# A change to a kernel

A Trainium2 kernel in raw Bass. Each change is traced through the code before it is run; then its result is given, and at the end why.

## The inputs

From the reference program:

~~~python
D_MODEL = 2048
BATCH = 1
SEQ = 512
DEPTH = 1
DEC_BATCH = 8
DEC_SEQ = 1
PAST_LEN = 2048
PAGE_SIZE = 128
MIX_WIDTH = D_MODEL
ATTN_WIDTH = MIX_WIDTH // 2
N_ATTN_HEADS = 8
DV = ATTN_WIDTH // N_ATTN_HEADS
DK = DV // 2
D_INNER = MIX_WIDTH - ATTN_WIDTH
SSM_HEADDIM = 64
N_SSM_HEADS = D_INNER // SSM_HEADDIM
N_GROUPS = 2
HEADS_PER_GROUP = N_SSM_HEADS // N_GROUPS
D_STATE = 128
CONV_W = 4
CONV_DIM = D_INNER + 2 * N_GROUPS * D_STATE
CHUNK = 128
Q_BLOCK = 128
D_FF = 4 * D_MODEL
PLE_DIM = 256
D_PROJ = 3 * ATTN_WIDTH + D_INNER + CONV_DIM + N_SSM_HEADS
NORM_EPS = 1e-6
SUBLN_EPS = 1e-5
kernel_name = "hymba_diffattn_ssd_step"
~~~

The reference program's inputs, by name, type and shape:

~~~text
x_prompt: float32 [1, 512, 2048]
x_sample: float32 [8, 1, 2048]
p_prompt: float32 [1, 1, 512, 256]
p_sample: float32 [1, 8, 1, 256]
cache_k: float32 [1, 160, 128, 8, 128]
cache_v: float32 [1, 160, 128, 8, 128]
page_table: int32 [8, 16]
state_ssm: float32 [1, 8, 16, 64, 128]
state_conv: float32 [1, 8, 3, 1536]
g_mix: float32 [1, 2048]
w_in: float32 [1, 2048, 5648]
lambda_q1: float32 [1, 64]
lambda_k1: float32 [1, 64]
lambda_q2: float32 [1, 64]
lambda_k2: float32 [1, 64]
w_subln: float32 [1, 128]
conv_w: float32 [1, 4, 1536]
conv_b: float32 [1, 1536]
dt_bias: float32 [1, 16]
a_log: float32 [1, 16]
d_skip: float32 [1, 16]
w_ssm_norm: float32 [1, 1024]
w_out: float32 [1, 2048, 2048]
g_ffn: float32 [1, 2048]
w_up: float32 [1, 2048, 8192]
w_down: float32 [1, 8192, 2048]
w_ple: float32 [1, 256, 2048]
w_ple_norm: float32 [1, 2048]
w_ple_gate: float32 [1, 2048, 2048]
g_final: float32 [2048]
~~~

## The kernel

This version passes the check below. Parts that the changes do not touch are left out, as marked.

~~~python
from contextlib import ExitStack
import concourse.bass as bass
from concourse import mybir
F32 = mybir.dt.float32
F32R = mybir.dt.float32r
I32 = mybir.dt.int32
ALU = mybir.AluOpType
ACT = mybir.ActivationFunctionType
AX = mybir.AxisListType.X
P = 128
D_MODEL = 2048
KT = D_MODEL // P
SEQ = 512
NB = 8
T = SEQ + NB
HALF = T // 2
QB = SEQ // P
PAST = 2048
PAGES = PAST // P
POOL = NB * PAGES + NB * PAGES // 4
AW = 1024
NH = 8
DK = 64
SCALE = DK ** -0.5
SLOPES = [2.0 ** -(h + 1) for h in range(NH)]
LAM_INIT = 0.2
NSH = 16
HD = 64
NS = 128
CONV_DIM = 1536
CW = 4
CT = CONV_DIM // P
D_PROJ = 3 * AW + 1024 + CONV_DIM + NSH
D_FF = 4 * D_MODEL
CHUNKS = D_FF // 512
PLE = 256
EPS = 1e-6
EPS_SUB = 1e-5
NEG = -1.0e30
LOW = -3.0e38
TQ, TK, TV, TX = 0, 8, 16, 24
TB_, TC_ = 8, 10
CX = TX
TZ = 16
TY = 8
JOBS = CT + 8
PT = 36
SL_DT = 4 * 22
SL_OUT = SL_DT + 2
SL_MLP = SL_OUT + 32
SL_PLE = SL_MLP + 16 * CHUNKS
SL_GATE = SL_PLE + 8
SL_ALL = SL_GATE + 32
G_DT = 22
G_OUT = 23
G_MLP = G_OUT + 8
G_PLE = G_MLP + 10 * CHUNKS
G_GATE = G_PLE + 8
def at(c, k, i):
    return c if i is None else i * k + c
class Chain:
    def __init__(self, eng, sem):
        self.eng, self.sem, self.n = eng, sem, 0
    def __call__(self, ins):
        ins.then_inc(self.sem, 1)
        self.n = self.n + 1
        self.eng.wait_ge(self.sem, self.n)
def build(nc, d, d_out):
    ctx = ExitStack()
    with ctx:
        base = (nc.sbuf_base + 31) // 32 * 32
        sizes = [("RAW", 8192), ("WH", 8192), ("WL", 8192), ("UH", 33280), ("UL", 33280),
                 ("PJ", PT * T * 4), ("XX", 37376), ("CC", 9216)]
        off, pos = {}, base
        for name, n in sizes:
            off[name] = pos
            pos += n
        def sb(name, shape, dt, where, delta=0):
            return nc.alloc_sbuf_tensor_at(name, [P] + shape, dt, offset=off[where] + delta)[:]
# ... lines 80 to 84 left out
        pj = sb("pj", [PT, T], F32, "PJ")
        cpos = [0]
        def const(name, shape, dt=F32):
            n = 4
            for s in shape:
                n *= s
            t = sb(name, shape, dt, "CC", cpos[0])
            cpos[0] += (n + 31) // 32 * 32
            assert cpos[0] <= 9216, cpos
            return t
        ident = const("ident", [P])
# ... lines 96 to 109 left out
        sums = const("sums", [3, 2])
        ptab = const("ptab", [NB * PAGES], I32)
# ... lines 112 to 118 left out
        cstrow = sb("cstrow", [CONV_DIM], F32, "XX", 17408)
        kpage = sb("kpage", [4, AW], F32, "XX")
        sc = sb("sc", [NB, PAGES + 1, 16], F32, "XX", 16384)
        qbc = sb("qbc", [AW], F32, "XX", 25088)
        zst = sb("zst", [2, T], F32, "XX", 29184)
        qtok1 = sb("qtok1", [AW], F32, "XX", 29184)
        xsg = sb("xsg", [KT, NB], F32, "XX", 24576)
        vpage = sb("vpage", [4, AW], F32, "XX")
        se = sb("se", [3, 2, SEQ], F32, "XX", 25088)
# ... lines 128 to 132 left out
        vstok = sb("vstok", [AW], F32, "UH", 40960)
# ... lines 134 to 136 left out
        wd = sb("wd", [NB, PAGES + 1, NH], F32, "UH", 58368)
# ... lines 138 to 150 left out
        def misc(name, shape):
            n = 4
            for s in shape:
                n *= s
            t = sb(name, shape, F32, "XX", mpos[0])
            mpos[0] += (n + 31) // 32 * 32
            assert mpos[0] <= 37376
            return t
# ... lines 159 to 172 left out
        dl = sb("dl", [2, QB, P], F32, "UH", 57344)
        cd = sb("cd", [2, QB, P], F32, "UH", 61440)
        fst = sb("fst", [8, NS], F32, "UH", 49152)
        zpad = sb("zpad", [2, 8, 120], F32, "XX", 16384)
        wnew = sb("wnew", [64], F32, "XX", 24064)
        oacc = sb("oacc", [AW], F32, "XX", 16384)
        yb = sb("yb", [3, T], F32, "UH", 32768)
        eb = sb("eb", [2, T], F32, "UH", 39008)
        sp5 = [sb(f"sp{i}", [T], F32, "UH", 16384 + 2080 * i) for i in range(5)]
        cs4 = sb("cs4", [CT, NB, 3], F32, "UH", 43168)
        csr = sb("csr", [CT, NB], F32, "UH", 44320)
# ... lines 184 to 198 left out
        ps = ctx.enter_context(nc.psum_tensor("ps", [P, 8, 512], F32))
        G_MIX, G_FFN, G_PLN, G_FIN, G_SSM, G_SUB, G_CB = 0, 16, 32, 48, 64, 72, 73
        q_scr = nc.dram_tensor("q_scr", (NB, AW), F32, kind="Internal").ap()
        z_scr = nc.dram_tensor("z_scr", (8, P, T), F32, kind="Internal").ap()
        bc_scr = nc.dram_tensor("bc_scr", (NB, 4, NS), F32, kind="Internal").ap()
        names = {}
        def sem(name):
            names[name] = ctx.enter_context(nc.semaphore(name))
            return names[name]
        raw_landed = [sem("raw_landed0"), sem("raw_landed1")]
        hi_ready, lo_ready, w_used = sem("hi_ready"), sem("lo_ready"), sem("w_used")
# ... lines 210 to 218 left out
        s_qt, s_qtc, s_qscr, s_qbc = sem("q_turned"), sem("q_rows"), sem("q_stored"), sem("q_spread")
        s_pt = sem("page_table_landed")
        s_kp = [sem(f"k_landed{i}") for i in range(4)]
        s_km, s_kr = sem("k_multiplied"), sem("k_reduced")
# ... lines 223 to 231 left out
        s_dv, s_dp, s_dex = sem("dec_vector_steps"), sem("dec_tensor_steps"), sem("dec_exp")
        s_vp = [sem(f"v_landed{i}") for i in range(4)]
        s_vu, s_wz = sem("v_used"), sem("page_weights_placed")
        s_nv = sem("new_values_added")
        s_dos, s_dor = sem("dec_out_selected"), sem("dec_out_copied")
        s_lam, s_lame = sem("lam_products"), sem("lam_exp")
        a_s, a_b, a_nm, a_e = sem("scores"), sem("biased"), sem("neg_max"), sem("exp_done")
        a_rs, a_e1, a_w, a_t = sem("inv_sum"), sem("second_scaled"), sem("weights"), sem("w_turned")
        a_wt, a_o, a_oc = sem("w_turned_copied"), sem("attn_out"), sem("attn_out_copied")
        c_dv, c_de = sem("conv_dec_sum"), sem("conv_dec_exp")
        c_i, c_v, c_e, c_p, c_m = (sem("conv_first"), sem("conv_sum"), sem("conv_exp"),
                                  sem("conv_plus"), sem("conv_act"))
# ... lines 244 to 272 left out
        block = ctx.enter_context(nc.Block())
        def wcols(w, row, col, rows=512, cols=256):
            return w[bass.ds(row, rows), bass.ds(col, cols)].rearrange("(k p) n -> p k n", p=P)
        w_in, w_out, w_up, w_down = d["w_in"][0], d["w_out"][0], d["w_up"][0], d["w_down"][0]
        w_ple, w_gate = d["w_ple"][0], d["w_ple_gate"][0]
        halves = lambda ap: ap.rearrange("p (h n) -> p h n", h=2)
        GB = [0, 4]
        def bank_view(g, m):
            b = GB[g % 2] + 2 * m
            return ps[:, b:b + 2, 0:HALF]
        def group_view(g):
            b = GB[g % 2]
            return ps[:, b:b + 4, 0:HALF].rearrange("p (m h) n -> p m h n", h=2)
        @block.sync
        def _(sp):
            for q in range(QB):
                sp.dma_start(xt[:, q, :], d["x_prompt"][0, q * P:(q + 1) * P, :]).then_inc(s_x, 16)
            sp.dma_start(xs[0:NB, :], d["x_sample"][:, 0, :]).then_inc(s_xs, 16)
            def load(src, c, per=0, i=None, elems=1024, k=4):
                sp.wait_ge(lo_ready, at(c + 1, per, i))
                dst = raw[:, c % 2, 0:elems].rearrange("p (k n) -> p k n", k=k)
                sp.dma_start(dst, src).then_inc(raw_landed[c % 2], 16)
            def load_in(c, i=None):
                g, k = c // 4, c % 4
                load(wcols(w_in, 512 * k, at(256 * g, 512, i)), c, 8, i)
            def pages(b0, i, j):
                for pg in range(2 * j, 2 * j + 2):
                    idx = sp.value_load(ptab[0:1, bass.ds(at(PAGES * b0 + pg, PAGES, i), 1)],
                                        min_val=0, max_val=POOL - 1)
                    sp.wait_ge(s_kr, at(16 * b0 + pg + 1, 16, i))
                    sp.dma_start(kpage[:, pg % 4, :], d["cache_k"][0][bass.ds(idx, 1)]
                                 .rearrange("o t h d -> (o t) (h d)")).then_inc(s_kp[pg % 4], 16)
            def spread_q(b0, i):
                sp.wait_ge(s_qscr, 16)
                sp.wait_ge(s_km, at(1, 16, i))
                sp.dma_start(qbc, q_scr[bass.ds(at(b0, 1, i), 1), :].to_broadcast([P, AW]))\
                    .then_inc(s_qbc, 16)
            sp.dma_start(ptab[0:1, :], d["page_table"].rearrange("b g -> (b g)").unsqueeze(0)).then_inc(s_pt, 16)
            for c in range(4):
                load_in(c)
            sp.wait_ge(s_pt, 16)
            with sp.Fori(0, 2) as i:
                for j in range(8):
                    load_in(4 + j, i)
            with sp.Fori(0, NB) as i:
                spread_q(0, i)
                for j in range(8):
                    pages(0, i, j)
                    load_in(20 + j, i)
            for c in range(84, SL_DT):
                load_in(c)
            for c in range(2):
                sp.wait_ge(lo_ready, SL_DT + c + 1)
                sp.dma_start(raw[:, c % 2, :].rearrange("p (k n) -> p k n", k=8)[:, :, 0:NSH],
                             wcols(w_in, 1024 * c, D_PROJ - NSH, 1024, NSH)).then_inc(raw_landed[c % 2], 16)
            def load_out(c, i=None):
                g, k = (c - SL_OUT) // 4, (c - SL_OUT) % 4
                load(wcols(w_out, 512 * k, at(256 * g, 256, i)), c, 4, i)
            for c in range(SL_OUT, SL_OUT + 2):
                load_out(c)
            sp.wait_ge(w_used, SL_OUT + 2)
            sp.dma_start(qtok[0:NB, :], q_scr).then_inc(s_qre, 16)
            for c in range(SL_OUT + 2, SL_OUT + 4):
                load_out(c)
            sp.wait_ge(s_kto, NH)
            sp.dma_start(d_out["k_prompt"][0, 0].rearrange("(q p) h d -> p q (h d)", p=P), ktok)\
                .then_inc(s_kst_out, 16)
# ... lines 340 to 353 left out
            sp.dma_start(pj[:, TZ:TZ + 8, :], z_scr.rearrange("t p n -> p t n")).then_inc(z_in, 16)
            sp.wait_ge(s_kr, 4 + NB * PAGES)
            with sp.Fori(0, NB) as i:
                for pg in range(PAGES):
                    idx = sp.value_load(ptab[0:1, bass.ds(at(pg, PAGES, i), 1)], min_val=0, max_val=POOL - 1)
                    sp.wait_ge(s_vu, at(pg + 1, PAGES, i))
                    sp.dma_start(vpage[:, pg % 4, :], d["cache_v"][0][bass.ds(idx, 1)]
                                 .rearrange("o t h d -> (o t) (h d)")).then_inc(s_vp[pg % 4], 16)
            src = d["state_ssm"][0].rearrange("b h p n -> (h p) b n")
            dst = d_out["ssm_sample"][0].rearrange("b h p n -> (h p) b n")
            sp.wait_ge(s_dor, 2)
            for t in range(2):
                sp.dma_start(stt[:, t], src[t * P:(t + 1) * P]).then_inc(g_in[t], 16)
            for t in range(8):
                sp.wait_ge(g_n, t + 1)
                sp.dma_start(dst[t * P:(t + 1) * P], stt[:, t % 2]).then_inc(g_out[t % 2], 16)
                if t < 6:
# ... lines 371 to 390 left out
            def load_up(n, chunk, per_c, per_n, i):
                for j in range(8):
                    g, k = j // 4, j % 4
                    load(wcols(w_up, 512 * k, at(512 * chunk + 256 * g, 512 * per_c, i)), n + j, per_n, i)
            def load_down(n, chunk, per_c, per_n, i):
                for j in range(8):
                    load(wcols(w_down, at(512 * chunk, 512 * per_c, i), 256 * j), n + j, per_n, i)
# ... lines 398 to 423 left out
        def _(act):
            A = act.activation
# ... lines 426 to 445 left out
            def hi(c, per=0, i=None):
                act.wait_ge(raw_landed[c % 2], at(16 * (c // 2 + 1), 8 * per, i))
                act.wait_ge(w_used, at(c + 1, per, i))
                A(wh[:, c % 2], raw[:, c % 2], ACT.Copy).then_inc(hi_ready, 1)
# ... lines 450 to 467 left out
            def hi8(c, i):
                for j in range(8):
                    hi(c + j, 8, i)
# ... lines 471 to 475 left out
            act.wait_ge(s_qtc, 1)
            act.dma_start(q_scr, qtok1[0:NB, :]).then_inc(s_qscr, 16)
            with act.Fori(0, 4) as i:
                hi8(18, i)
# ... lines 480 to 485 left out
                        .then_inc(s_zout, 16)
            with act.Fori(0, 3) as i:
                hi8(66, i)
            hi(SL_OUT)
            hi(SL_OUT + 1)
            for t in range(NH):
                act.wait_ge(s_kt, t + 1)
                A(ktok[:, :, t * P:(t + 1) * P], ps[:, 2 * t % 4, :].rearrange("p (q n) -> p q n", q=QB),
                  ACT.Copy).then_inc(s_kto, 1)
            act.wait_ge(s_rt3, 1)
            A(kstok[0:NB, :].rearrange("p (b n) -> p b n", b=2), ps[0:NB, 4:6, :], ACT.Copy)\
                .then_inc(s_kso, 1)
            act.wait_ge(s_lam, 2)
            A(lams[:, 0:2], lams[:, 0:2], ACT.Exp).then_inc(s_lame, 1)
            act.wait_ge(s_dv, 3)
            A(sc, sc, ACT.Exp, scale=SCALE).then_inc(s_dex, 1)
            UN = NH * QB
            def a_exp(u):
                n = (u % QB + 1) * P
                act.wait_ge(a_nm, u + 1)
                for c in range(2):
                    A(se[:, u % 3, c, 0:n], se[:, u % 3, c, 0:n], ACT.Exp, bias=nmx[:, u % 3, c:c + 1],
                      scale=SCALE, accum_out=sums[:, u % 3, c:c + 1]).then_inc(a_e, 1)
            def a_second(u):
                n = (u % QB + 1) * P
                act.wait_ge(a_rs, u + 1)
                A(se[:, u % 3, 1, 0:n], se[:, u % 3, 1, 0:n], ACT.Copy, scale=rsum[:, u % 3, 1:2])\
                    .then_inc(a_e1, 1)
            def a_wcopy(u):
                h, q = u // QB, u % QB
                act.wait_ge(a_t, u + 1)
                if h >= 2:
                    act.wait_ge(a_o, h - 1)
                else:
                    act.wait_ge(s_kst_out, 16)
                A(wt[:, h % 2, 0:q + 1, q * P:(q + 1) * P],
                  ps[:, 3 + u % 2, 0:(q + 1) * P].rearrange("p (k n) -> p k n", n=P), ACT.Copy)\
                    .then_inc(a_wt, 1)
            def a_out(h):
                act.wait_ge(a_o, h + 1)
                A(pj[:, TQ + h, 0:SEQ], ps[:, 5, :], ACT.Copy).then_inc(a_oc, 1)
            def a_tap(j):
                if j == 0:
                    act.wait_ge(s_out, 16 * 6)
                if j >= 3:
                    act.wait_ge(c_m, j - 2)
                A(yb[:, j % 3, 0:SEQ], pj[:, TX + j, 0:SEQ], ACT.Identity,
                  bias=gcol[:, G_CB + j:G_CB + j + 1],
                  scale=cwcol[:, 3 * CT + j:3 * CT + j + 1]).then_inc(c_i, 1)
            def a_sigmoid(j):
                if j >= 2:
                    act.wait_ge(c_m, j - 1)
                if j < CT:
                    if j == 0:
                        act.wait_ge(s_nv, 1)
                        act.wait_ge(s_out, 16 * 6)
                    act.wait_ge(c_v, j + 1)
                    A(eb[:, j % 2, 0:SEQ], yb[:, j % 3, 0:SEQ], ACT.Exp, scale=-1.0).then_inc(c_e, 1)
                else:
                    if j == CT:
                        act.wait_ge(z_in, 16)
                    A(eb[:, j % 2], pj[:, TZ + j - CT, :], ACT.Exp, scale=-1.0).then_inc(c_e, 1)
            for s in range(UN + 5):
                if 3 <= s < CT + 3:
                    a_tap(s - 3)
                if 5 <= s < JOBS + 5:
                    a_sigmoid(s - 5)
                if s == 4:
                    act.wait_ge(c_dv, 1)
                    A(csr, pj[:, TX:TX + CT, SEQ:T], ACT.Exp, scale=-1.0).then_inc(c_de, 1)
                if s < UN:
                    a_exp(s)
                if 1 <= s <= UN:
                    a_second(s - 1)
                if 3 <= s < UN + 3:
                    a_wcopy(s - 3)
                if s >= 8 and s % QB == 0:
                    a_out((s - 8) // QB)
            act.wait_ge(d_v, 1)
            A(sp5[1][0:NSH], sp5[1][0:NSH], ACT.Exp, scale=-1.0).then_inc(d_s, 1)
            act.wait_ge(s_small, 16 * 16)
            A(hcol[0:NSH, 2:3], hcol[0:NSH, 1:2], ACT.Exp).then_inc(d_s, 1)
            act.wait_ge(d_v, 2)
            A(sp5[3][0:NSH], sp5[2][0:NSH], ACT.Ln).then_inc(d_s, 1)
            act.wait_ge(d_v, 3)
            A(ecat[0:NSH, 0:NB], sp5[4][0:NSH, SEQ:T], ACT.Exp).then_inc(d_s, 1)
            act.wait_ge(e_t, 3)
            A(decb, ps[:, 1, 256:320].rearrange("p (h c) -> p h c", c=QB), ACT.Exp).then_inc(e_dx, 1)
            act.wait_ge(e_c, 4)
            A(dsk, dsk, ACT.Exp).then_inc(e_dx, 1)
            act.wait_ge(e_t, 4)
            A(bcrow[0:NB], ps[0:NB, 5, :].rearrange("p (k n) -> p k n", k=4), ACT.Copy).then_inc(g_bc, 1)
            act.wait_ge(g_bc, 1)
            act.dma_start(bc_scr, bcrow[0:NB]).then_inc(g_bs, 16)
            act.wait_ge(g_bs, 16)
            act.wait_ge(s_vu, 16 * NB + 4)
            for k in range(4):
                act.dma_start(bcb[:, k], bc_scr[:, k].unsqueeze(0).to_broadcast([P, NB, NS]))\
# ... lines 584 to 625 left out
            def square(c, per, i):
                act.wait_ge(h_e, at(c + 1, per, i))
                act.wait_ge(h_a, at(c + 1, per, i))
                src = hT[:, bass.ds(at(2 * c, 2 * per, i), 2), :] if i is not None else hT[:, 2 * c:2 * c + 2, :]
                A(sq, src, ACT.Square).then_inc(h_q, 1)
# ... lines 631 to 641 left out
            def hidden(c, per, i, slot, m):
                act.wait_ge(m_t, at(2 * (c + 1), 2 * per, i))
                act.wait_ge(m_l, at(c + 1, per, i))
                chain(A(sq, tm, ACT.Square))
                A(hh[:, slot, 2 * m:2 * m + 2], sq, ACT.Copy).then_inc(m_q, 1)
            def up(n, c, per_n, per_c, i, slot):
                for m in range(2):
                    for j in range(1, 5):
                        hi(n + 4 * m + j, per_n, i)
                    hidden(c + m, per_c, i, slot, m)
            def down(n, per_n, i):
                for j in range(1, 9):
                    hi(n + j, per_n, i)
# ... lines 655 to 682 left out
            def gate(c, per, i):
                act.wait_ge(x_c, at(c + 1, per, i))
                A(tm, tm, ACT.Exp, scale=-1.0).then_inc(x_e, 1)
            def gate_sq(c, per, i):
                act.wait_ge(x_h, at(c + 2, per, i))
                act.wait_ge(h_a, at(16 + c + 1, per, i))
                src = hT[:, bass.ds(at(2 * c, 2 * per, i), 2), :] if i is not None else hT[:, 2 * c:2 * c + 2, :]
                A(sq, src, ACT.Square).then_inc(h_q, 1)
# ... lines 691 to 709 left out
            for q in range(QB + 1):
                for r in (0, 2):
# ... lines 712 to 714 left out
                    src = ps[:, 2 + u % 6, :] if q < QB else ps[0:NB, 2 + u % 6, :]
                    A(dst, src, ACT.Copy).then_inc(y_c, 1)
        @block.gpsimd
        def _(pool):
# ... lines 719 to 729 left out
            pool.memset(ones, 1.0).then_inc(s_const, 1)
            pool.memset(epsc[:, 0:1], EPS).then_inc(s_const, 1)
            pool.memset(epsc[:, 1:2], EPS_SUB).then_inc(s_const, 1)
            with pool.Fori(0, NB) as i:
                pool.wait_ge(s_qbc, at(16, 16, i))
                for pg in range(PAGES):
                    s = pg % 4
                    pool.wait_ge(s_kp[s], at(16 * (pg // 4 + 1), 4 * PAGES, i))
                    pool.tensor_tensor(kpage[:, s], kpage[:, s], qbc, ALU.mult).then_inc(s_km, 1)
            pool.wait_ge(w_used, SL_OUT + 2)
            pool.iota(dist, pattern=[[1, 896]], base=-384, channel_multiplier=-1,
                      allow_small_or_imprecise_dtypes=True).then_inc(s_dc, 1)
            pool.iota(ddist, pattern=[[P, PAGES]], base=-PAST, channel_multiplier=1,
                      allow_small_or_imprecise_dtypes=True).then_inc(s_dc, 1)
            pool.wait_ge(s_dc, 2)
            pool.affine_select(out=dist, in_=dist, compare_op=ALU.is_ge, fill=NEG, base=384,
                               pattern=[[-1, 896]], channel_multiplier=1).then_inc(s_dc, 1)
            for h in range(NH):
                pool.tensor_scalar(dbias[:, :, 2 * h:2 * h + 2],
                                   ddist.unsqueeze(2).to_broadcast([P, PAGES, 2]),
                                   SLOPES[h] / SCALE, 1.0, ALU.mult, ALU.mult).then_inc(s_dc, 1)
            pool.memset(sc[:, :, PAGES, :], NEG).then_inc(s_dc, 1)
            for j in range(JOBS):
                n = SEQ if j < CT else T
                pool.wait_ge(c_e, j + 1)
                pool.tensor_scalar(eb[:, j % 2, 0:n], eb[:, j % 2, 0:n], 3.0e38, 1.0, ALU.min, ALU.add)\
                    .then_inc(c_p, 1)
            for c in range(QB):
                pool.wait_ge(e_xd, 8)
                pool.wait_ge(e_dx, 2)
# ... lines 760 to 799 left out
            def add_squares(c, per, i):
                pool.wait_ge(h_q, at(c + 1, per, i))
                step(pool.tensor_tensor(acc, acc, sq[:, 0], ALU.add))
                ins = pool.tensor_tensor(acc, acc, sq[:, 1], ALU.add)
                ins.then_inc(h_a, 1)
                pool.wait_ge(h_a, at(c + 2, per, i))
# ... lines 806 to 829 left out
        def _(pe):
# ... lines 831 to 880 left out
            def group(n, g, per_n, per_g, i):
                pe.wait_ge(group_free, at(g + 1, per_g, i))
                for j in range(4):
                    slab(n + j, per_n, i, [(k, uh[:, 4 * j + k], ul[:, 4 * j + k]) for k in range(4)], 2,
                         j == 0, j == 3, GB[g % 2], 256)
# ... lines 886 to 928 left out
            UN = NH * QB
            def scores(u):
                h, q = u // QB, u % QB
                n = (q + 1) * P
                for c in range(2):
                    j = 2 * u + c
                    if j >= 3:
                        pe.wait_ge(a_b, j - 2)
                    mm(ps[:, j % 3, 0:n], pj[64 * c:64 * c + 64, TQ + h, q * P:(q + 1) * P],
                       pj[64 * c:64 * c + 64, TK + h, 0:n], start=True, stop=True).then_inc(a_s, 1)
            def turn(u):
                q = u % QB
                pe.wait_ge(a_w, u + 1)
                if u >= 2:
                    pe.wait_ge(a_wt, u - 1)
                for k in range(q + 1):
                    last = pe.transpose(ps[:, 3 + u % 2, k * P:(k + 1) * P],
                                        se[:, u % 3, 0, k * P:(k + 1) * P], ident)
                last.then_inc(a_t, 1)
            def values(h):
                pe.wait_ge(a_wt, 4 * (h + 1))
                if h >= 1:
                    pe.wait_ge(a_oc, h)
                for k in range(QB):
                    last = mm(ps[:, 5, k * P:SEQ], vtok[:, k, h * P:(h + 1) * P],
                              wt[:, h % 2, k, k * P:SEQ], start=(k == 0), stop=(k == QB - 1))
                last.then_inc(a_o, 1)
            def page_values(n):
                b = n // PAGES
                if n % 8 == 0:
                    pe.wait_ge(s_wz, n // 8 + 2)
                pe.wait_ge(s_vp[n % 4], 16 * (n // 4 + 1))
                w_ = zpad[:, n // 8 % 2, n % 8, 56 - 8 * b:120 - 8 * b]
                for f in range(2):
                    last = mm(ps[0:64, 6 + f, :], w_, vpage[:, n % 4, f * 512:(f + 1) * 512],
                              start=False, stop=(n == NB * PAGES - 1))
                last.then_inc(s_vu, 1)
            pe.wait_ge(s_wz, 1)
            for f in range(2):
                last = mm(ps[0:64, 6 + f, :], wnew[0:NB, :], vstok[0:NB, f * 512:(f + 1) * 512],
                          start=True, stop=False)
            last.then_inc(s_nv, 1)
            pe.wait_ge(s_vso, 2)
            for s in range(UN + 5):
                if s < UN:
                    scores(s)
                if 2 <= s < UN + 2:
                    turn(s - 2)
                if s >= 7 and s % QB == 3:
                    values(s // QB - 1)
                for n in range(4 * s, min(4 * s + 4, NB * PAGES)):
                    page_values(n)
            pe.wait_ge(s_dor, 1)
            for h in range(NH):
                last = mm(ps[:, 7, NB * h:NB * (h + 1)], oacc[0:64, h * P:(h + 1) * P], ident[0:64, h:64:NH],
                          start=True, stop=True)
            last.then_inc(s_dos, 1)
            pe.wait_ge(d_v, 4)
            pe.wait_ge(a_oc, NH)
# ... lines 988 to 1001 left out
            last.then_inc(e_t, 1)
            pe.wait_ge(c_m, CT)
            for k in range(4):
                last = pe.transpose(ps[0:NB, 5, k * P:(k + 1) * P], pj[:, CX + 8 + k, SEQ:T], ident)
# ... lines 1006 to 1038 left out
            def spread(h):
                if h >= 2:
                    pe.wait_ge(f_c, h - 1)
                    pe.wait_ge(f_d, h - 1)
                mm(ps[:, 4 + h % 2, :], ident[0:NSH, h:h + 1].to_broadcast([NSH, P]), acs[0:NSH, :],
                   start=True, stop=True).then_inc(f_a, 1)
# ... lines 1045 to 1078 left out
            def out_slab(g, j):
                slab(SL_OUT + 4 * g + j, 0, None, [(k, uh[:, 4 * j + k], ul[:, 4 * j + k]) for k in range(4)],
                     2, j == 0, j == 3, GB[(G_OUT + g) % 2], 256)
# ... lines 1082 to 1133 left out
            def norm_sum(g_free, n):
                pe.wait_ge(group_free, g_free)
                for f in range(2):
                    last = mm(ps[:, f, 0:HALF], ones, acc[:, f * HALF:(f + 1) * HALF], start=True, stop=True)
                last.then_inc(h_s, 1)
# ... lines 1139 to 1142 left out
            def up(n, g, per_n, per_g, i, first=False):
                group(n, g, per_n, per_g, i)
                if first:
                    pe.wait_ge(h_rt, 1)
                group(n + 4, g + 1, per_n, per_g, i)
            def down(n, g, per_n, per_g, i, slot, c, per_c):
                pe.wait_ge(m_l, at(2 * c + 3, 2 * per_c, i))
                for j in range(8):
                    pe.wait_ge(group_free, at(g + j + 1, per_g, i))
                    slab(n + j, per_n, i, [(k, hh[:, slot, k], hl[:, slot, k]) for k in range(4)], 2,
                         True, True, GB[(g + j) % 2], 256)
# ... lines 1154 to 1201 left out
        def _(dve):
# ... lines 1203 to 1206 left out
            def lo(c, per=0, i=None):
                dve.wait_ge(hi_ready, at(c + 1, per, i))
                tt(wl[:, c % 2], raw[:, c % 2], wh[:, c % 2].bitcast(F32), ALU.subtract).then_inc(lo_ready, 1)
# ... lines 1210 to 1241 left out
            def evac(g, per, i, dst):
                dve.wait_ge(w_used, at(4 * (g + 1) + 2, 4 * per, i))
                tt(dst.rearrange("p m (h n) -> p m h n", h=2), group_view(g), r_b, ALU.mult)\
                    .then_inc(group_free, 1)
            def keys(b0, i, j):
                for pg in range(2 * j, 2 * j + 2):
                    dve.wait_ge(s_km, at(16 * b0 + pg + 2, 16, i))
                    dve.tensor_reduce(sc[:, bass.ds(at(b0, 1, i), 1), pg, :],
                                      kpage[:, pg % 4].rearrange("p (c n) -> p c n", n=DK).unsqueeze(1),
                                      AX, ALU.add).then_inc(s_kr, 1)
            def tiles(c, k, i):
                return pj[:, bass.ds(at(c, k, i), 2), :]
# ... lines 1254 to 1264 left out
            with dve.Fori(0, 2) as i:
                for j in range(8):
                    lo(50 + j, 8, i)
                    keys(4, i, j)
                    if j % 4 == 3:
# ... lines 1270 to 1272 left out
                        else:
                            dve.wait_ge(s_zout, at(32, 32, i))
                        dve.wait_ge(w_used, at(4 * (12 + m + 1) + 2, 8, i))
                        tt(zst.rearrange("p m (h n) -> p m h n", h=2), group_view(m), r_b, ALU.mult)\
                            .then_inc(s_zst, 1)
# ... lines 1278 to 1286 left out
                lo(82 + j)
                if j % 4 == 3:
                    evac(20 + j // 4, 0, None, pj[:, 32 + 2 * (j // 4):34 + 2 * (j // 4), :])
            lo(SL_OUT)
            lo(SL_OUT + 1)
            dve.wait_ge(w_used, SL_OUT + 2)
            tt(halves(dtt[0:NSH]), ps[0:NSH, 0:2, 0:HALF], halves(rstd[0:NSH]), ALU.mult).then_inc(group_free, 1)
            for t in range(NH):
# ... lines 1295 to 1314 left out
            dve.wait_ge(s_dc, 12)
            dve.wait_ge(s_kr, 4 + NB * PAGES)
            scf = sc.rearrange("p b g c -> p b (g c)")
            link(tt(scf[:, :, 0:256], scf[:, :, 0:256],
# ... lines 1319 to 1341 left out
            UN = NH * QB
# ... lines 1343 to 1357 left out
            def inverse(u):
                dve.wait_ge(a_e, 2 * u + 2)
                link(dve.reciprocal(rsum[:, u % 3, :], sums[:, u % 3, :]))
                ts(rsum[:, u % 3, 1:2], rsum[:, u % 3, 1:2], lams[:, 3:4], None, ALU.mult).then_inc(a_rs, 1)
            def weights(u):
                n = (u % QB + 1) * P
                dve.wait_ge(a_e1, u + 1)
                stt_(se[:, u % 3, 0, 0:n], se[:, u % 3, 0, 0:n], rsum[:, u % 3, 0:1], se[:, u % 3, 1, 0:n],
                     ALU.mult, ALU.add).then_inc(a_w, 1)
            def place(n):
                if n >= 2:
                    dve.wait_ge(s_vu, 4 + 8 * (n - 1))
                dve.tensor_copy(zpad[:, n % 2, :, 56:64], wd[:, n // 2, 8 * (n % 2):8 * (n % 2) + 8, :])\
                    .then_inc(s_wz, 1)
            link(dve.memset(zpad, 0.0))
            dve.tensor_copy(wnew[0:NB].rearrange("p (b h) -> p b h", h=NH), wd[0:NB, :, PAGES, :])\
                .then_inc(s_wz, 1)
            place(0)
            def taps(j):
                dve.wait_ge(c_i, j + 1)
                for k in (2, 1, 0):
                    back = 3 - k
                    y_ = yb[:, j % 3, back:SEQ]
                    ins = stt_(y_, pj[:, TX + j, 0:SEQ - back], cwcol[:, k * CT + j:k * CT + j + 1], y_,
                               ALU.mult, ALU.add)
                    if k:
                        link(ins)
                    else:
                        ins.then_inc(c_v, 1)
            def silu(j):
                dve.wait_ge(c_p, j + 1)
                n = SEQ if j < CT else T
                e_ = eb[:, j % 2, 0:n]
                link(dve.reciprocal(e_, e_))
                if j < CT:
                    tt(pj[:, TX + j, 0:SEQ], yb[:, j % 3, 0:SEQ], e_, ALU.mult).then_inc(c_m, 1)
                else:
                    z_ = pj[:, TZ + j - CT, :]
                    tt(z_, z_, e_, ALU.mult).then_inc(c_m, 1)
            cw = cwcol.rearrange("p (j t) -> p t j", t=CT)
            xnew = pj[:, TX:TX + CT, SEQ:T]
            for s in range(UN + 2):
# ... lines 1400 to 1402 left out
                    inverse(s - 1)
                if s >= 2:
                    weights(s - 2)
                if s % 2 == 0 and s // 2 + 1 < 2 * NB:
                    place(s // 2 + 1)
                if s == 3:
                    dve.wait_ge(s_out, 16 * 6)
                    dve.wait_ge(s_nv, 1)
                    link(tt(cs4, cst.rearrange("p t (b j) -> p t b j", j=3),
                            cw[:, :, 0:3].unsqueeze(2).to_broadcast([P, CT, NB, 3]), ALU.mult))
                    link(dve.tensor_reduce(csr, cs4, AX, ALU.add))
                    link(tt(csr, csr, gcol[:, G_CB:G_CB + CT].unsqueeze(2).to_broadcast([P, CT, NB]), ALU.add))
                    link(tt(xnew, xnew, cw[:, :, 3:4].to_broadcast([P, CT, NB]), ALU.mult))
                    tt(xnew, xnew, csr, ALU.add).then_inc(c_dv, 1)
                if s == 5:
                    dve.wait_ge(c_de, 1)
                    link(ts(csr, csr, 3.0e38, 1.0, ALU.min, ALU.add))
                    link(dve.reciprocal(csr, csr))
# ... lines 1421 to 1423 left out
                if 6 <= s < JOBS + 6:
                    silu(s - 6)
            dve.wait_ge(s_vu, 4 + NB * PAGES)
            dve.tensor_copy(oacc[0:64, :].rearrange("p (f n) -> p f n", f=2), ps[0:64, 6:8, :]).then_inc(s_dor, 1)
            dve.wait_ge(s_dos, 1)
            dve.wait_ge(a_oc, NH)
            dve.tensor_copy(pj[:, TQ:TQ + NH, SEQ:T],
                            ps[:, 7, 0:64].rearrange("p (h b) -> p h b", h=NH)).then_inc(s_dor, 1)
            X, E, U, L, M = [v[0:NSH] for v in sp5]
            link(ts(X, dtt[0:NSH], hcol[0:NSH, 0:1], None, ALU.add))
            stt_(E, X, -1.0, X, ALU.mult, ALU.max).then_inc(d_v, 1)
            dve.wait_ge(d_s, 2)
# ... lines 1436 to 1553 left out
            def relu(n, g, c, per_n, per_c, i):
                dve.wait_ge(w_used, at(n, per_n, i))
                for m in range(2):
                    stt_(halves(tm[:, m]), bank_view(g, m), 0.0, halves(rstd), ALU.max, ALU.mult)\
                        .then_inc(m_t, 1)
                dve.wait_ge(m_t, at(2 * c + 2, 2 * per_c, i))
                dve.sem_inc(group_free, 1)
            def hidden_lo(c, per_c, i, slot, m):
                dve.wait_ge(m_q, at(c + 1, per_c, i))
                tt(hl[:, slot, 2 * m:2 * m + 2], sq, hh[:, slot, 2 * m:2 * m + 2].bitcast(F32), ALU.subtract)\
                    .then_inc(m_l, 1)
            def up(n, g, c, per_n, per_c, i, slot):
                for m in range(2):
                    for j in range(1, 4):
                        lo(n + 4 * m + j, per_n, i)
                    relu(n + 4 * m + 4, g + m, c + m, per_n, per_c, i)
                    lo(n + 4 * m + 4, per_n, i)
                    hidden_lo(c + m, per_c, i, slot, m)
            def down_add(n, g, j, per_n, i):
                dve.wait_ge(w_used, at(n + j + 1, per_n, i))
                x_ = hT[:, 2 * j:2 * j + 2].rearrange("p m (h n) -> p m h n", h=2)
                tt(x_, x_, group_view(g + j), ALU.add).then_inc(group_free, 1)
            def down(n, g, per_n, i):
                for j in range(8):
                    down_add(n, g, j, per_n, i)
                    lo(n + j + 1, per_n, i)
# ... lines 1580 to 1617 left out
            def gate(c, per, i):
                dve.wait_ge(w_used, at(SL_GATE + 4 * (c + 1) + 2, 4 * per, i))
                dve.wait_ge(x_h, at(c + 1, per, i))
                ts(tm.rearrange("p m (h n) -> p m h n", h=2), group_view(G_GATE + c), -87.0, None, ALU.max)\
                    .then_inc(x_c, 1)
                dve.wait_ge(x_c, at(c + 1, per, i))
                dve.sem_inc(group_free, 1)
                dve.wait_ge(x_p, at(c + 1, per, i))
                dve.reciprocal(tm, tm).then_inc(x_r, 1)
            def gate_add(c, per, i):
                dve.wait_ge(x_m, at(c + 1, per, i))
                x_ = hT[:, bass.ds(at(2 * c, 2 * per, i), 2), :] if i is not None else hT[:, 2 * c:2 * c + 2, :]
                tt(x_, x_, tm, ALU.add).then_inc(x_h, 1)
# ... lines 1631 to 1658 left out
INPUTS = ["x_prompt", "x_sample", "p_prompt", "p_sample", "cache_k", "cache_v", "page_table", "state_ssm",
# ... lines 1660 to 1662 left out
OUTPUTS = [("y_prompt", (1, SEQ, D_MODEL)), ("y_sample", (NB, 1, D_MODEL)),
# ... lines 1664 to 1667 left out
def kernel(**inputs):
# ... lines 1669 to 1673 left out
    for name in INPUTS:
        a = np.ascontiguousarray(inputs[name])
        arrays[f"in_{name}"] = a
        ins[name] = nc.dram_tensor(f"in_{name}", a.shape, mybir.dt.from_np(a.dtype), kind="ExternalInput").ap()
    for name, shape in OUTPUTS:
        outs[name] = nc.dram_tensor(f"out_{name}", shape, F32, kind="ExternalOutput").ap()
# ... lines 1680 to 1683 left out
~~~

## The check

Each version is built for the chip and then run in the instruction-level simulator with its race detector on. The run must end, and the outputs must be finite and agree with the reference within bounds. A version can fail by a data race, a semaphore race, a deadlock, NaN or inf, wrong values, a read of memory that it has not written, or a refusal by the build. The simulator fills memory that was never written with NaN and refuses most reads of bytes that still belong to an earlier tile.

## Change 1, to the kernel above

~~~diff
--- before.py
+++ after.py
@@ -70,7 +70,7 @@
     with ctx:
         base = (nc.sbuf_base + 31) // 32 * 32
         sizes = [("RAW", 8192), ("WH", 8192), ("WL", 8192), ("UH", 33280), ("UL", 33280),
-                 ("PJ", PT * T * 4), ("XX", 37376), ("CC", 9216)]
+                 ("PJ", PT * T * 4), ("XX", 37504), ("CC", 9216)]
         off, pos = {}, base
         for name, n in sizes:
             off[name] = pos
@@ -119,9 +119,9 @@
         cstrow = sb("cstrow", [CONV_DIM], F32, "XX", 17408)
         kpage = sb("kpage", [4, AW], F32, "XX")
         sc = sb("sc", [NB, PAGES + 1, 16], F32, "XX", 16384)
-        qbc = sb("qbc", [AW], F32, "XX", 25088)
-        zst = sb("zst", [2, T], F32, "XX", 29184)
-        qtok1 = sb("qtok1", [AW], F32, "XX", 29184)
+        qbc = sb("qbc", [2, AW], F32, "XX", 25088)
+        zst = sb("zst", [2, T], F32, "XX", 33280)
+        qtok1 = sb("qtok1", [AW], F32, "XX", 33280)
         xsg = sb("xsg", [KT, NB], F32, "XX", 24576)
         vpage = sb("vpage", [4, AW], F32, "XX")
         se = sb("se", [3, 2, SEQ], F32, "XX", 25088)
@@ -173,8 +173,10 @@
         dl = sb("dl", [2, QB, P], F32, "UH", 57344)
         cd = sb("cd", [2, QB, P], F32, "UH", 61440)
         fst = sb("fst", [8, NS], F32, "UH", 49152)
-        zpad = sb("zpad", [2, 8, 120], F32, "XX", 16384)
-        wnew = sb("wnew", [64], F32, "XX", 24064)
+        vlo = sb("vlo", [4, AW], F32R, "XX")
+        vhi = sb("vhi", [4, AW], F32R, "WH")
+        zpad = sb("zpad", [2, 4, 184], F32R, "XX", 16384)
+        wnew = sb("wnew", [P], F32, "XX", 22272)
         oacc = sb("oacc", [AW], F32, "XX", 16384)
         yb = sb("yb", [3, T], F32, "UH", 32768)
         eb = sb("eb", [2, T], F32, "UH", 39008)
@@ -232,7 +234,7 @@
         s_dv, s_dp, s_dex = sem("dec_vector_steps"), sem("dec_tensor_steps"), sem("dec_exp")
         s_vp = [sem(f"v_landed{i}") for i in range(4)]
         s_vu, s_wz = sem("v_used"), sem("page_weights_placed")
-        s_nv = sem("new_values_added")
+        s_nv, s_vh, s_vl = sem("new_values_added"), sem("v_hi"), sem("v_lo")
         s_dos, s_dor = sem("dec_out_selected"), sem("dec_out_copied")
         s_lam, s_lame = sem("lam_products"), sem("lam_exp")
         a_s, a_b, a_nm, a_e = sem("scores"), sem("biased"), sem("neg_max"), sem("exp_done")
@@ -292,20 +294,19 @@
                 sp.wait_ge(lo_ready, at(c + 1, per, i))
                 dst = raw[:, c % 2, 0:elems].rearrange("p (k n) -> p k n", k=k)
                 sp.dma_start(dst, src).then_inc(raw_landed[c % 2], 16)
-            def load_in(c, i=None):
+            def load_in(c, i=None, per=8):
                 g, k = c // 4, c % 4
-                load(wcols(w_in, 512 * k, at(256 * g, 512, i)), c, 8, i)
-            def pages(b0, i, j):
-                for pg in range(2 * j, 2 * j + 2):
-                    idx = sp.value_load(ptab[0:1, bass.ds(at(PAGES * b0 + pg, PAGES, i), 1)],
-                                        min_val=0, max_val=POOL - 1)
-                    sp.wait_ge(s_kr, at(16 * b0 + pg + 1, 16, i))
+                load(wcols(w_in, 512 * k, at(256 * g, 64 * per, i)), c, per, i)
+            def pages(c, i):
+                for pg in range(2 * c, 2 * c + 2):
+                    idx = sp.value_load(ptab[0:1, bass.ds(at(pg, 32, i), 1)], min_val=0, max_val=POOL - 1)
+                    sp.wait_ge(s_kr, at(pg + 1, 32, i))
                     sp.dma_start(kpage[:, pg % 4, :], d["cache_k"][0][bass.ds(idx, 1)]
                                  .rearrange("o t h d -> (o t) (h d)")).then_inc(s_kp[pg % 4], 16)
-            def spread_q(b0, i):
-                sp.wait_ge(s_qscr, 16)
-                sp.wait_ge(s_km, at(1, 16, i))
-                sp.dma_start(qbc, q_scr[bass.ds(at(b0, 1, i), 1), :].to_broadcast([P, AW]))\
+            def spread_q(b, i):
+                if b:
+                    sp.wait_ge(s_km, at(16 * (b - 1) + 1, 32, i))
+                sp.dma_start(qbc[:, b % 2], q_scr[bass.ds(at(b, 2, i), 1), :].to_broadcast([P, AW]))\
                     .then_inc(s_qbc, 16)
             sp.dma_start(ptab[0:1, :], d["page_table"].rearrange("b g -> (b g)").unsqueeze(0)).then_inc(s_pt, 16)
             for c in range(4):
@@ -314,11 +315,21 @@
             with sp.Fori(0, 2) as i:
                 for j in range(8):
                     load_in(4 + j, i)
-            with sp.Fori(0, NB) as i:
-                spread_q(0, i)
-                for j in range(8):
-                    pages(0, i, j)
-                    load_in(20 + j, i)
+            sp.wait_ge(s_qscr, 16)
+            spread_q(0, None)
+            pages(0, None)
+            with sp.Fori(0, 3) as i:
+                for j in range(16):
+                    if j % 8 == 4:
+                        spread_q(j // 8 + 1, i)
+                    pages(j + 1, i)
+                    load_in(20 + j, i, 16)
+            for j in range(48, 64):
+                if j == 52:
+                    spread_q(7, None)
+                if j < 63:
+                    pages(j + 1, None)
+                load_in(20 + j)
             for c in range(84, SL_DT):
                 load_in(c)
             for c in range(2):
@@ -332,8 +343,6 @@
                 load_out(c)
             sp.wait_ge(w_used, SL_OUT + 2)
             sp.dma_start(qtok[0:NB, :], q_scr).then_inc(s_qre, 16)
-            for c in range(SL_OUT + 2, SL_OUT + 4):
-                load_out(c)
             sp.wait_ge(s_kto, NH)
             sp.dma_start(d_out["k_prompt"][0, 0].rearrange("(q p) h d -> p q (h d)", p=P), ktok)\
                 .then_inc(s_kst_out, 16)
@@ -364,6 +373,8 @@
             sp.wait_ge(s_dor, 2)
             for t in range(2):
                 sp.dma_start(stt[:, t], src[t * P:(t + 1) * P]).then_inc(g_in[t], 16)
+            for c in range(SL_OUT + 2, SL_OUT + 4):
+                load_out(c)
             for t in range(8):
                 sp.wait_ge(g_n, t + 1)
                 sp.dma_start(dst[t * P:(t + 1) * P], stt[:, t % 2]).then_inc(g_out[t % 2], 16)
@@ -486,8 +497,6 @@
                         .then_inc(s_zout, 16)
             with act.Fori(0, 3) as i:
                 hi8(66, i)
-            hi(SL_OUT)
-            hi(SL_OUT + 1)
             for t in range(NH):
                 act.wait_ge(s_kt, t + 1)
                 A(ktok[:, :, t * P:(t + 1) * P], ps[:, 2 * t % 4, :].rearrange("p (q n) -> p q n", q=QB),
@@ -545,7 +554,14 @@
                     if j == CT:
                         act.wait_ge(z_in, 16)
                     A(eb[:, j % 2], pj[:, TZ + j - CT, :], ACT.Exp, scale=-1.0).then_inc(c_e, 1)
+            def a_page(n):
+                if n < NB * PAGES:
+                    act.wait_ge(s_vp[n % 4], 16 * (n // 4 + 1))
+                    act.wait_ge(s_vu, n + 1)
+                    A(vhi[:, n % 4], vpage[:, n % 4], ACT.Copy).then_inc(s_vh, 1)
+            act.wait_ge(w_used, SL_OUT + 2)
             for s in range(UN + 5):
+                a_page(4 * s)
                 if 3 <= s < CT + 3:
                     a_tap(s - 3)
                 if 5 <= s < JOBS + 5:
@@ -553,14 +569,20 @@
                 if s == 4:
                     act.wait_ge(c_dv, 1)
                     A(csr, pj[:, TX:TX + CT, SEQ:T], ACT.Exp, scale=-1.0).then_inc(c_de, 1)
+                a_page(4 * s + 1)
                 if s < UN:
                     a_exp(s)
+                a_page(4 * s + 2)
                 if 1 <= s <= UN:
                     a_second(s - 1)
                 if 3 <= s < UN + 3:
                     a_wcopy(s - 3)
+                a_page(4 * s + 3)
                 if s >= 8 and s % QB == 0:
                     a_out((s - 8) // QB)
+            act.wait_ge(s_vu, 4 + NB * PAGES)
+            hi(SL_OUT)
+            hi(SL_OUT + 1)
             act.wait_ge(d_v, 1)
             A(sp5[1][0:NSH], sp5[1][0:NSH], ACT.Exp, scale=-1.0).then_inc(d_s, 1)
             act.wait_ge(s_small, 16 * 16)
@@ -730,12 +752,13 @@
             pool.memset(ones, 1.0).then_inc(s_const, 1)
             pool.memset(epsc[:, 0:1], EPS).then_inc(s_const, 1)
             pool.memset(epsc[:, 1:2], EPS_SUB).then_inc(s_const, 1)
-            with pool.Fori(0, NB) as i:
-                pool.wait_ge(s_qbc, at(16, 16, i))
-                for pg in range(PAGES):
-                    s = pg % 4
-                    pool.wait_ge(s_kp[s], at(16 * (pg // 4 + 1), 4 * PAGES, i))
-                    pool.tensor_tensor(kpage[:, s], kpage[:, s], qbc, ALU.mult).then_inc(s_km, 1)
+            with pool.Fori(0, NB // 2) as i:
+                for b in range(2):
+                    pool.wait_ge(s_qbc, at(16 * (b + 1), 32, i))
+                    for pg in range(PAGES * b, PAGES * (b + 1)):
+                        s = pg % 4
+                        pool.wait_ge(s_kp[s], at(16 * (pg // 4 + 1), 8 * PAGES, i))
+                        pool.tensor_tensor(kpage[:, s], kpage[:, s], qbc[:, b], ALU.mult).then_inc(s_km, 1)
             pool.wait_ge(w_used, SL_OUT + 2)
             pool.iota(dist, pattern=[[1, 896]], base=-384, channel_multiplier=-1,
                       allow_small_or_imprecise_dtypes=True).then_inc(s_dc, 1)
@@ -749,11 +772,17 @@
                                    ddist.unsqueeze(2).to_broadcast([P, PAGES, 2]),
                                    SLOPES[h] / SCALE, 1.0, ALU.mult, ALU.mult).then_inc(s_dc, 1)
             pool.memset(sc[:, :, PAGES, :], NEG).then_inc(s_dc, 1)
-            for j in range(JOBS):
-                n = SEQ if j < CT else T
-                pool.wait_ge(c_e, j + 1)
-                pool.tensor_scalar(eb[:, j % 2, 0:n], eb[:, j % 2, 0:n], 3.0e38, 1.0, ALU.min, ALU.add)\
-                    .then_inc(c_p, 1)
+            for s in range(NH * QB):
+                for n in range(4 * s, 4 * s + 4):
+                    pool.wait_ge(s_vh, n + 1)
+                    pool.tensor_tensor(vlo[:, n % 4], vpage[:, n % 4], vhi[:, n % 4].bitcast(F32), ALU.subtract)\
+                        .then_inc(s_vl, 1)
+                    j = s - 5
+                    if n % 4 == 1 and 0 <= j < JOBS:
+                        m = SEQ if j < CT else T
+                        pool.wait_ge(c_e, j + 1)
+                        pool.tensor_scalar(eb[:, j % 2, 0:m], eb[:, j % 2, 0:m], 3.0e38, 1.0, ALU.min, ALU.add)\
+                            .then_inc(c_p, 1)
             for c in range(QB):
                 pool.wait_ge(e_xd, 8)
                 pool.wait_ge(e_dx, 2)
@@ -955,33 +984,38 @@
                 last.then_inc(a_o, 1)
             def page_values(n):
                 b = n // PAGES
-                if n % 8 == 0:
-                    pe.wait_ge(s_wz, n // 8 + 2)
-                pe.wait_ge(s_vp[n % 4], 16 * (n // 4 + 1))
-                w_ = zpad[:, n // 8 % 2, n % 8, 56 - 8 * b:120 - 8 * b]
-                for f in range(2):
-                    last = mm(ps[0:64, 6 + f, :], w_, vpage[:, n % 4, f * 512:(f + 1) * 512],
-                              start=False, stop=(n == NB * PAGES - 1))
+                if n % 4 == 0:
+                    pe.wait_ge(s_wz, n // 4 + 2)
+                pe.wait_ge(s_vl, n + 1)
+                w_ = zpad[:, n // 4 % 2, n % 4, 56 - 8 * b:184 - 8 * b]
+                for v, en in ((vhi, False), (vlo, n == NB * PAGES - 1)):
+                    for f in range(2):
+                        last = mm(ps[:, 6 + f, :], w_, v[:, n % 4, f * 512:(f + 1) * 512], start=False, stop=en)
                 last.then_inc(s_vu, 1)
             pe.wait_ge(s_wz, 1)
             for f in range(2):
-                last = mm(ps[0:64, 6 + f, :], wnew[0:NB, :], vstok[0:NB, f * 512:(f + 1) * 512],
+                last = mm(ps[:, 6 + f, :], wnew[0:NB, :], vstok[0:NB, f * 512:(f + 1) * 512],
                           start=True, stop=False)
             last.then_inc(s_nv, 1)
             pe.wait_ge(s_vso, 2)
             for s in range(UN + 5):
+                pages = iter(range(4 * s, min(4 * s + 4, NB * PAGES)))
                 if s < UN:
                     scores(s)
+                    page_values(next(pages))
                 if 2 <= s < UN + 2:
                     turn(s - 2)
+                if s < UN:
+                    page_values(next(pages))
                 if s >= 7 and s % QB == 3:
                     values(s // QB - 1)
-                for n in range(4 * s, min(4 * s + 4, NB * PAGES)):
+                for n in pages:
                     page_values(n)
             pe.wait_ge(s_dor, 1)
             for h in range(NH):
-                last = mm(ps[:, 7, NB * h:NB * (h + 1)], oacc[0:64, h * P:(h + 1) * P], ident[0:64, h:64:NH],
-                          start=True, stop=True)
+                for r0 in (0, 64):
+                    last = mm(ps[:, 7, NB * h:NB * (h + 1)], oacc[r0:r0 + 64, h * P:(h + 1) * P],
+                              ident[r0:r0 + 64, r0 + h:r0 + 64:NH], start=(r0 == 0), stop=(r0 == 64))
             last.then_inc(s_dos, 1)
             pe.wait_ge(d_v, 4)
             pe.wait_ge(a_oc, NH)
@@ -1287,8 +1321,6 @@
                 lo(82 + j)
                 if j % 4 == 3:
                     evac(20 + j // 4, 0, None, pj[:, 32 + 2 * (j // 4):34 + 2 * (j // 4), :])
-            lo(SL_OUT)
-            lo(SL_OUT + 1)
             dve.wait_ge(w_used, SL_OUT + 2)
             tt(halves(dtt[0:NSH]), ps[0:NSH, 0:2, 0:HALF], halves(rstd[0:NSH]), ALU.mult).then_inc(group_free, 1)
             for t in range(NH):
@@ -1366,11 +1398,14 @@
                      ALU.mult, ALU.add).then_inc(a_w, 1)
             def place(n):
                 if n >= 2:
-                    dve.wait_ge(s_vu, 4 + 8 * (n - 1))
-                dve.tensor_copy(zpad[:, n % 2, :, 56:64], wd[:, n // 2, 8 * (n % 2):8 * (n % 2) + 8, :])\
-                    .then_inc(s_wz, 1)
-            link(dve.memset(zpad, 0.0))
-            dve.tensor_copy(wnew[0:NB].rearrange("p (b h) -> p b h", h=NH), wd[0:NB, :, PAGES, :])\
+                    dve.wait_ge(s_vu, 4 + 4 * (n - 1))
+                b, p0 = n // 4, 4 * (n % 4)
+                w_, z_ = wd[:, b, p0:p0 + 4, :], zpad[:, n % 2]
+                link(dve.tensor_copy(z_[:, :, 56:64], w_))
+                tt(z_[:, :, 120:128], w_, z_[:, :, 56:64].bitcast(F32), ALU.subtract).then_inc(s_wz, 1)
+            link(dve.memset(zpad.bitcast(F32), 0.0))
+            link(dve.memset(wnew[0:NB], 0.0))
+            dve.tensor_copy(wnew[0:NB, 0:64].rearrange("p (b h) -> p b h", h=NH), wd[0:NB, :, PAGES, :])\
                 .then_inc(s_wz, 1)
             place(0)
             def taps(j):
@@ -1403,8 +1438,8 @@
                     inverse(s - 1)
                 if s >= 2:
                     weights(s - 2)
-                if s % 2 == 0 and s // 2 + 1 < 2 * NB:
-                    place(s // 2 + 1)
+                if s + 1 < 4 * NB:
+                    place(s + 1)
                 if s == 3:
                     dve.wait_ge(s_out, 16 * 6)
                     dve.wait_ge(s_nv, 1)
@@ -1424,11 +1459,13 @@
                 if 6 <= s < JOBS + 6:
                     silu(s - 6)
             dve.wait_ge(s_vu, 4 + NB * PAGES)
-            dve.tensor_copy(oacc[0:64, :].rearrange("p (f n) -> p f n", f=2), ps[0:64, 6:8, :]).then_inc(s_dor, 1)
+            dve.tensor_copy(oacc.rearrange("p (f n) -> p f n", f=2), ps[:, 6:8, :]).then_inc(s_dor, 1)
             dve.wait_ge(s_dos, 1)
             dve.wait_ge(a_oc, NH)
             dve.tensor_copy(pj[:, TQ:TQ + NH, SEQ:T],
                             ps[:, 7, 0:64].rearrange("p (h b) -> p h b", h=NH)).then_inc(s_dor, 1)
+            lo(SL_OUT)
+            lo(SL_OUT + 1)
             X, E, U, L, M = [v[0:NSH] for v in sp5]
             link(ts(X, dtt[0:NSH], hcol[0:NSH, 0:1], None, ALU.add))
             stt_(E, X, -1.0, X, ALU.mult, ALU.max).then_inc(d_v, 1)
~~~

### Trace

1. The hunks, in order.
- `sizes`: XX 37376 to 37504.
- `qbc` becomes [2, AW]; `zst` and `qtok1` move to XX+33280.
- `vlo` (F32R) at XX+0, `vhi` at WH+0, `zpad` [2,4,184] F32R, `wnew` [128] at XX+22272.
- New semaphores `s_vh`, `s_vl`.
- SP: `load_in` takes `per`; `pages` and `spread_q` are rewritten; prologue, `Fori(0, 3)` of 16 steps, unrolled tail.
- SP: loads SL_OUT+2 and +3 move behind the `s_dor` wait.
- ACT: `hi(SL_OUT)` and +1 move after attention; `a_page` is added.
- Pool: `Fori(0, NB // 2)` over two `qbc` halves; the `vlo` subtraction is interleaved with the `c_p` jobs.
- PE: page values with M=128, hi and lo, banks 6-7; pages spread over the step; selection uses two row halves into bank 7.
- DVE: `place` per four pages; `oacc` on 128 partitions; `lo(SL_OUT)` and +1 moved.

2. Space. PJ is 36*520*4 = 74880. The sum is 3*8192 + 2*33280 + 74880 + 37504 + 9216 = 212736. Against 208 KiB = 212992 that leaves 256 bytes for `base`, where the old sum left 384. The value of `nc.sbuf_base` is not printed, so a small risk stays. In XX: `qbc` 25088..33280, `qtok1` 33280..37376, `zst` 33280..37440, under 37504. `zpad` is 2*4*184*4 = 5888, ending at 22272, where `wnew` starts and runs to 22784. `vhi` is 16384 bytes and covers WH and WL exactly. Hidden XX tensors beyond 33344 (lines 138 to 172) cannot be compared.

3. Input slabs. `at(256 * g, 64 * per, i)` with per 16 steps 1024 columns for four groups, which is right. The loop gives c = 20..67, the tail 68..83, then 84..87. Wait `lo_ready >= c+1+16i` keeps its form.

4. K pages. `pages(0, None)` gives 0,1. Trip i=0 gives 2..33, i=2 gives 66..97, and the tail j=48..62 gives 98..127. Each exactly once. Is there a cycle with DVE? At step J, SP needs `s_kr >= 2J+4`; with the initial 4 implied by `4 + NB * PAGES`, this means pages 0..2J-1 reduced, the work of `keys` J-1. That needs slab 18+J-1 and pages 2J-1, both issued earlier. The left-out DVE loop is only partly printed, but `lo(50 + j)` with `keys(4, ...)` fits this pairing. No cycle.

5. Query rows. Rows 1,2 / 3,4 / 5,6 come in the loop, 7 at j=52. `spread_q(2)` at i=0 waits `s_km >= 17`; with the initial 1 that is pages 0..15, the last readers of `qbc[:, 0]`. Can row b+1's DMA fill row b's count on `s_qbc`? Row 1 is issued at j=4 after `pages(4)`, whose page 9 waited `s_kr >= 10`, so page 5 was reduced and Pool had passed `s_qbc >= 16`. Row 2 is issued after page 25 waited `s_kr >= 26`, so page 21 was reduced and Pool had passed 32. Row 7: page 105 waited 106, so page 101 was reduced, in block 6. Never two in flight. `qbc[:, 1]` lies over the old `qtok1` place, but `qtok1` has moved and `s_qscr >= 16` precedes anyway.

6. V page n=5. SP loads slot 1 after `s_vu >= 6`, page 1 used. ACT waits `s_vp[1] >= 32` and `s_vu >= 6`, writes `vhi[:, 1]`. Pool waits `s_vh >= 6` and subtracts in place, since `vlo` and `vpage` share bytes at equal element positions. PE waits `s_vl >= 6`, reads both, increments `s_vu`. Page 9's DMA waits 10, page 5 used. Pool lacks a wait on `s_vp`, but `s_vh` carries it.

7. WH and WL before the first page. `act.wait_ge(w_used, SL_OUT + 2)`, with the initial 2, means slab SL_OUT-1 is used. The SL_OUT slabs no longer sit there. Afterwards `act.wait_ge(s_vu, 4 + NB * PAGES)` precedes `hi(SL_OUT)`, and DVE has the same wait before `lo(SL_OUT)`. Both orders close.

8. Moved slabs. SP waits `s_dor >= 2`, then SL_OUT+2 waits for `lo(SL_OUT)`. DVE reaches it right after the second `s_dor` increment and needs `hi(SL_OUT)`, which needs only landed raw data and `s_vu`. `load_out` of SL_OUT and +1 still precedes. No engine in that chain waits for the later loads.

9. Weights. Slice `56 - 8*b:184 - 8*b` for b=0 puts hi in columns 0..7 and lo in 64..71; for b=7, slice 0:128, in 56..63 and 120..127. The bound 184 is met. `place(n)` waits `4 + 4*(n-1)`: pages through 4n-5 used, the readers of that half. PE page 4 waits `s_wz >= 3`, supplied by wnew, place(0), place(1). The last is place(31) at s=30. `wnew` is zeroed in 64..127, so the `start=True` matmul defines all 128 partitions of banks 6 and 7.

10. Interleaving, middle step s=10. PE: scores(10) needs `a_b` from DVE step 9; page 40 needs place(10) from DVE step 9 and `a_page(40)`; turn(8) needs weights(8) in DVE step 10. DVE step 10 needs scores(10), ACT step 9, and pages through 39 from PE step 9. ACT: `a_page(41)` needs page 37, PE step 9 after turn(7); `a_page(43)` needs page 39, PE step 9. `a_tap(7)` needs silu(4) in DVE step 10, which needs `c_p` 5, done by Pool at its s=9 after n=37; `a_page(37)` is in ACT step 9. `a_sigmoid(5)` precedes `a_page(41)`, matching Pool's `n % 4 == 1`. No cycle. At s=11, values(1) needs `a_wt >= 8`, the copy of unit 7 in ACT step 10. The last job, j=19, falls at Pool s=24, below 32. Steps 32 to 36 have no pages, and `pages` is empty there.

11. Selection into bank 7. Row halves 0 and 64 pick 8b+h and 64+8b+h, giving hi plus lo. `start=(r0 == 0)` clears bank 7's bits for each h, harmless because earlier h columns are finished. But these are K=64 matmuls at partitions 0 and 64, different row tiles, back to back into one bank with 8 columns. The Trainium skill, on PSUM, says two TensorE writes from different row tiles into one bank and quadrant raise a collision, and that software must keep them apart. No wait stands between them. `scores` also uses halves 0 and 64, but in different banks. Whether the race detector follows row tiles is not shown; in program order the values are right.

12. Operand legality. Pool touches only SBUF; VectorE reads PSUM once per instruction; each matmul writes at most 512 columns, one bank. `ident[64:128, 64+h:128:8]` has eight columns. The `mm` helper is unseen. `oacc` at 16384 overwrites `zpad` only after `s_vu >= 132`.

13. Weighing. Counts, slots and layout close everywhere printed. The riskiest new access is the pair of row tiles in bank 7; on hardware it is a hazard, and a detector that models it would report a bank conflict. After it comes the 256-byte space margin. The in-place `vlo` is closed by `pool.wait_ge(s_vh, n + 1)` and `pe.wait_ge(s_vl, n + 1)`. The forecast is a pass, with the bank conflict as the main alternative.

Verdict before the run: it passes the check (chance of passing: 66 in 100).

### Result

The version failed with a data race.

~~~text
PsumBankConflict: PSUM bank conflict (core 0): PE WRITE(ps) and the earlier PE WRITE(ps) both use PSUM bank 7, partitions 0-31, and nothing orders them: the earlier instruction is PE instruction #5213 and engine PE is only synchronized with PE instructions through #5208. PSUM collision: two Tensor Engine matmuls from different row tiles (stationary operands at SBUF partitions 0 and 64, tiling mode 64x128) write the same PSUM bank quadrant (partitions 0-127 and 0-127) without ordering. The PE array runs different row tiles of one tiling mode concurrently; on trn2 this is NRT error 1004 (PSUM_COLLISION) at 4 or more fp32 columns per matmul and silently wrong sums at 1-2 columns.
Prior Instruction I-7228 :  PE Matmult wait:S[dec_out_copied]>=1 out=[dt.float32@ps_set+3584:[[4096, 128], [1, 8]]] in=[dt.float32@ident_55_set:[[128, 64], [8, 8]], dt.float32@oacc_131_set:[[1024, 64], [1, 128]]] start_tensor_calc=True stop_tensor_calc=False tile_size=(64, 128) tile_position=(0, 0) 
Current Instruction I-7229 :  PE Matmult out=[dt.float32@ps_set+3584:[[4096, 128], [1, 8]]] in=[dt.float32@ident_55_set+8256:[[128, 64], [8, 8]], dt.float32@oacc_131_set+65536:[[1024, 64], [1, 128]]] start_tensor_calc=False stop_tensor_calc=True tile_size=(64, 128) tile_position=(64, 0) 
~~~

## Trying a fix

Step 11 found this. I-7228 reads `oacc_131_set` from partition 0 and I-7229 from partition 64, tile size (64, 128), both writing bank 7. Both operands must span all 128 rows, with `ident` columns choosing the half.

~~~diff
--- before.py
+++ after.py
@@ -1015,6 +1015,6 @@
             for h in range(NH):
                 for r0 in (0, 64):
-                    last = mm(ps[:, 7, NB * h:NB * (h + 1)], oacc[r0:r0 + 64, h * P:(h + 1) * P],
-                              ident[r0:r0 + 64, r0 + h:r0 + 64:NH], start=(r0 == 0), stop=(r0 == 64))
+                    last = mm(ps[:, 7, NB * h:NB * (h + 1)], oacc[:, h * P:(h + 1) * P],
+                              ident[:, r0 + h:r0 + 64:NH], start=(r0 == 0), stop=(r0 == 64))
             last.then_inc(s_dos, 1)
             pe.wait_ge(d_v, 4)
~~~

Both matmuls of each head now use one full row tile, so queue order suffices. Columns `r0 + h:r0 + 64:NH` still give eight values and select rows 8b+h, then 64+8b+h; the other rows add zero because all 128 rows of `oacc` are written and should be finite. No count or space changes. The remaining risk is a later fault, perhaps around the moved SL_OUT slabs, that this stop hid; a pass is more likely. Chance of passing: 85 in 100.

The patched version passed the check.

The run confirms that the pair in bank 7 was the only fault the check finds; the patched version was not run on a chip. The patch cures it and gives up no part of the change: hi and lo are still summed by two matmuls per head, now in one row tile. "Both operands must span all 128 rows" is too strong: waits on completion would also order the matmuls, between the two halves of a head and also between heads, since the half at partition 64 of one head is followed in bank 7 by the half at partition 0 of the next. No other printed place needs mending.

## Why change 1 failed

The deciding rule stands in the message and in the Trainium skill on PSUM: different row tiles may not write one bank and quadrant at the same time, and software must order them. Issue order on PE is not enough. Before the change every selection matmul read `oacc[0:64, ...]`, one row tile, so no wait was needed.

A chip would be harmed: each matmul writes 8 fp32 columns, and the skill gives error 1004 from 4 columns.

The trace in hindsight. Step 11 found the pair and the rule and wrote "No wait stands between them", but then left it open with "Whether the race detector follows row tiles is not shown". Step 13 turned that doubt into a forecast of a pass. The check counts such an unordered pair of PSUM writes as a data race, and the pair does not depend on the schedule of the other engines, so the forecast should have been a failure.

Step 11 also dismissed `scores` with "but in different banks". That holds for neighbours only: scores j and j+3 share bank `j % 3` from opposite halves. What protects them is `if j >= 3: pe.wait_ge(a_b, j - 2)`, likely a wait through DVE on the earlier score, whose lines are left out. That line shows the ordering which the new loop lacks.

The second risk, 256 bytes left in step 2, was no fault: the patched version keeps the same layout and passes.

To carry over. When two matmuls of one tiling mode lie in different row tiles, such as stationary operands of 64 rows at partitions 0 and 64, and both write one PSUM bank and quadrant, look for a wait that proves the earlier one complete, whether they add into one sum or write different columns. If there is neither such a wait nor an explicit drain between them, treat it as a certain bank conflict.
